# A two-layer trunk: windowed mixing, then stick-breaking attention over normalised heads

A Trainium2 kernel in Tile, and a series of changes to it. Each change is traced through the code, then its result is given.

The sequence of 2048 rows is handled in four chunks of 512, with most matmul operands split into a high and a low F32R half. In the first part a list of steps runs 16 layer steps per chunk and, after each odd chunk, 21 `run_block` steps that form q, k and v for a couple of chunks. `run_block` calls `tick()` once per row tile; `later` and the first-in, first-out `lag` queue use those ticks to issue `normed` and `finish`, which turn the heads and write `qd` and `kd` in DRAM. The second part loads these tiles, multiplies q by k on the Tensor engine, takes a Sigmoid on the Scalar engine and a running product on the Vector engine, and then does the output projections. Semaphores are generated from the order of tile accesses in the code, and slots of each tag are handed out in the order of first writes.

## The inputs

The reference program's inputs, by name, type and shape:

~~~text
x: float32 [1, 2048, 1024]
p: float32 [2, 1, 2048, 256]
a_norm: float32 [1, 1024]
a_w_in: float32 [1, 1024, 2048]
a_w_group: float32 [1, 4, 256, 256]
a_scale: float32 [1, 1024]
a_w_out: float32 [1, 1024, 1024]
kv_norm: float32 [1024]
w_kv: float32 [1024, 2048]
k_norm: float32 [64]
b_norm: float32 [1, 1024]
b_w_in: float32 [1, 1024, 2048]
b_q_norm: float32 [1, 64]
b_w_out: float32 [1, 1024, 1024]
ple_w: float32 [2, 256, 1024]
ple_gate_w: float32 [2, 1024, 1024]
~~~

## The kernel

This version passes the check below. Parts that the changes do not touch are left out, as marked.

~~~python
from contextlib import ExitStack
import concourse.bass as bass
import concourse.tile as tile
from concourse import mybir
from concourse._compat import with_exitstack
from concourse.masks import make_identity
F32 = mybir.dt.float32
F32R = mybir.dt.float32r
AF = mybir.ActivationFunctionType
ALU = mybir.AluOpType
AX = mybir.AxisListType
P = 128
D = 1024
S = 2048
KT = D // P
NH = 16
HD = 64
PLE = 256
W5 = 512
NSUB = S // W5
EPS = 1e-6
WIN = (2, 4, 8, 16)
HALO = 16
def f(ap):
    return ap.bitcast(F32)
@with_exitstack
def trunk_kernel(ctx, tc, x, p, a_norm, a_w_in, a_w_group, a_scale, a_w_out, kv_norm, w_kv,
                 k_norm, b_norm, b_w_in, b_q_norm, b_w_out, ple_w, ple_gate_w, out):
    nc = tc.nc
    V, A, G, T = nc.vector, nc.scalar, nc.gpsimd, nc.tensor
    cp = ctx.enter_context(tc.tile_pool(name="cp", bufs=1))
    dram = ctx.enter_context(tc.tile_pool(name="dram", bufs=1, space=bass.MemoryType.DRAM))
    ident = cp.tile([P, P], F32, name="ident")
    make_identity(nc, ident)
    ones = cp.tile([P, 1], F32, name="ones")
    V.memset(ones, 1.0)
    neghalf = cp.tile([P, 8], F32, name="neghalf")
    V.memset(neghalf, -0.5)
    rcnt = cp.tile([P, 4, HALO], F32, name="rcnt")
# ... lines 40 to 43 left out
    g_a = cp.tile([P, KT], F32, name="g_a")
    gains = cp.tile([P, 3 * KT], F32, name="gains")
    g_s, g_b, g_kv = (gains[:, i * KT : (i + 1) * KT] for i in range(3))
    gqk = cp.tile([P, 1], F32, name="gqk")
    r2all = cp.tile([P, NSUB, 4], F32, name="r2all")
    r2s = [r2all[:, s, :] for s in range(NSUB)]
    x2d = [[dram.tile([P, W5], F32, name=f"x2d{s}_{o}") for o in range(KT)] for s in range(NSUB)]
    x2p = [[dram.tile([P, 2, W5], F32, name=f"x2p{s}_{o}") for o in range(KT)] for s in range(NSUB)]
    zd = [[dram.tile([P, W5], F32, name=f"zd{s}_{o}") for o in range(KT)] for s in range(NSUB)]
    qd = [[dram.tile([P, 2, W5], F32, name=f"qd{s}_{m}") for m in range(NH // 2)] for s in range(NSUB)]
    kd = [[dram.tile([P, 2, W5], F32, name=f"kd{s}_{m}") for m in range(NH // 2)] for s in range(NSUB)]
    vd = [[dram.tile([8, P, 4, P], F32, name=f"vd{s}_{b}") for b in range(2)] for s in range(NSUB)]
    ve = [[dram.tile([4, W5], F32, name=f"ve{s}_{b}") for b in range(2)] for s in range(NSUB)]
    wod = [dram.tile([P, 2, 2, 4, P], F32, name=f"wod{o}") for o in range(KT)]
    wgd = [dram.tile([P, 2, 2, 4, P], F32, name=f"wgd{o}") for o in range(KT)]
    wzd = [dram.tile([P, 2, 2, 4, P], F32, name=f"wzd{o}") for o in range(KT)]
    wld = [dram.tile([P, 2, 2, P], F32, name=f"wld{o}") for o in range(KT)]
    wtd = {(kind, t, k): dram.tile([P, W5], F32, name=f"wt_{kind}{t}_{k}")
           for kind in "qkv" for t in (1, 2, 3, 4) for k in range(4)}
    def rsqrt_mean(out_ap, ss, n, pool, tag):
        w = ss.shape[-1]
        ms = pool.tile([P, w], F32, tag=tag + "ms", name="ms")
        G.tensor_scalar(out=ms, in0=ss, scalar1=1.0 / n, scalar2=EPS, op0=ALU.mult, op1=ALU.add)
        G.tensor_tensor(out=out_ap, in0=ms, in1=neghalf[:, 0:w], op=ALU.pow)
    state = {"w": 0, "first": True, "u": 0, "d": 0}
    split_once = {}
    def load_w(pools, src, kts, c0, n, gain=None, kept=None, stay=lambda ins: ins):
        wpairs = pools
        units = []
        srcr = src.rearrange("(k q) n -> q k n", q=P)
        kk = min(W5 // n, kts)
        for k0 in range(0, kts, kk):
            state["u"] += 1
            pr = wpairs[state["u"] % 2].tile([P, 2, kk, n], F32R, tag="wpair", name="wpair")
            units.append(pr)
            if (kept, c0, k0) in split_once:
                nc.sync.dma_start(out=f(pr), in_=split_once[kept, c0, k0])
                continue
            raw = io.tile([P, kk, n], F32, tag="io", name="wraw")
            (nc.scalar if state["first"] else nc.sync).dma_start(out=raw, in_=srcr[:, k0 : k0 + kk, c0 : c0 + n])
            if gain is None:
                stay(A.copy(out=pr[:, 0], in_=raw))
                state["w"] += 1
                (G if state["w"] % 3 else V).tensor_tensor(out=pr[:, 1], in0=raw, in1=f(pr[:, 0]), op=ALU.subtract)
            else:
                for j in range(kk):
                    g = gain[:, k0 + j : k0 + j + 1]
                    A.activation(out=pr[:, 0, j], in_=raw[:, j], func=AF.Identity, scale=g)
                    V.scalar_tensor_tensor(out=pr[:, 1, j], in0=raw[:, j], scalar=g, in1=f(pr[:, 0, j]),
                                           op0=ALU.mult, op1=ALU.subtract)
            if kept is not None:
                d = split_once[kept, c0, k0] = dram.tile([P, 2, kk, n], F32, name=f"{kept}_{c0}_{k0}")
                nc.sync.dma_start(out=d, in_=f(pr))
        return units
    def load_block(pools, src, base, gain, kind, block):
        wpairs = pools
        units = []
        for k in range(4):
            state["u"] += 1
            pr = wpairs[state["u"] % 2].tile([P, 2, 1, W5], F32R, tag="wpair", name="wpair")
            units.append(pr)
            raw = io.tile([P, W5], F32, tag="io", name="wraw")
            if block in (1, 2, 3, 4):
                nc.sync.dma_start(out=raw, in_=wtd[kind, block, k])
                A.copy(out=pr[:, 0, 0], in_=raw)
                state["w"] += 1
                (G if state["w"] % 2 else V).tensor_tensor(out=pr[:, 1, 0], in0=raw, in1=f(pr[:, 0, 0]),
                                                           op=ALU.subtract)
            else:
                row, half = {"11": (0, 0), "21": (4, 0), "22": (4, 1)}[block]
                col = base + (half ^ (kind == "v")) * W5
                nc.sync.dma_start(out=raw, in_=src[(row + k) * P : (row + k + 1) * P, col : col + W5])
                g = gain[:, row + k : row + k + 1]
                A.activation(out=pr[:, 0, 0], in_=raw, func=AF.Identity, scale=g)
                V.scalar_tensor_tensor(out=pr[:, 1, 0], in0=raw, scalar=g, in1=f(pr[:, 0, 0]),
                                       op0=ALU.mult, op1=ALU.subtract)
        return units
    def wst(units, kt, hl, c0, n=P):
        kk = units[0].shape[2]
        return units[kt // kk][:, hl, kt % kk, c0 : c0 + n]
# ... lines 124 to 135 left out
    io = ctx.enter_context(tc.tile_pool(name="io", bufs=10))
    act = ctx.enter_context(tc.tile_pool(name="act", bufs=22))
    wboth = ctx.enter_context(tc.tile_pool(name="wboth", bufs=6))
    psboth = ctx.enter_context(tc.tile_pool(name="psboth", bufs=2, space=bass.MemoryType.PSUM))
    def pair(nm):
        return act.tile([P, 2, W5], F32R, tag="act", name=nm)
    def load_q(c, h):
        qa = io.tile([P, W5], F32R, tag="io", name="qa")
        qb = io.tile([P, W5], F32R, tag="io", name="qb")
        rows = qd[c][h // 2][h % 2 * HD : (h % 2 + 1) * HD]
        for l in range(2):
            nc.sync.dma_start(out=f(qa)[l * HD : (l + 1) * HD], in_=rows[:, l])
            nc.sync.dma_start(out=f(qb)[(1 - l) * HD : (2 - l) * HD], in_=rows[:, l])
        return qa, qb
    def load_k(kc, h):
        kk = io.tile([P, W5], F32R, tag="io", name="kk")
        rows = kd[kc][h // 2][h % 2 * HD : (h % 2 + 1) * HD]
        for l in range(2):
            nc.sync.dma_start(out=f(kk)[l * HD : (l + 1) * HD], in_=rows[:, l])
        return kk
    def load_v(kc, h):
        vv = io.tile([P, 4, P], F32R, tag="io", name="vv")
        nc.sync.dma_start(out=f(vv), in_=vd[kc][h // 8][h % 8])
        return vv
    def stored(src):
        units = []
        for u in [src[:, 0], src[:, 1]] if len(src.shape) == 5 else [src]:
            pr = wboth.tile([P, 2, u.shape[2], P], F32R, tag="wpair", name="wpair")
            nc.sync.dma_start(out=f(pr), in_=u)
            units.append(pr)
        return units
    early = {"v": [], "s": []}
    with ExitStack() as st:
        wpair = st.enter_context(tc.tile_pool(name="wpair", bufs=6))
        wp = (wpair, wboth)
        t2 = st.enter_context(tc.tile_pool(name="t2", bufs=2))
        psd = st.enter_context(tc.tile_pool(name="psd", bufs=4, space=bass.MemoryType.PSUM))
        pst = st.enter_context(tc.tile_pool(name="pst", bufs=2, space=bass.MemoryType.PSUM))
        def dense():
            state["d"] += 1
            return (psd if state["d"] % 3 else psboth).tile([P, W5], F32, tag="psd", name="psd")
        def turned():
            return pst.tile([P, 4, P], F32, tag="pst", name="pst")
        def tmp(nm):
            return t2.tile([P, W5], F32, tag="tmp", name=nm, bufs=8)
        hp = st.enter_context(tc.tile_pool(name="hp", bufs=1))
        halo = [[hp.tile([P, HALO], F32, name=f"halo{o}_{i}") for i in range(2)] for o in range(KT)]
        for o in range(KT):
            V.memset(halo[o][0], 0.0)
        def bcast(r, nm, rb=None):
            ps = turned()
            for j in range(4):
                ins = T.transpose(ps[:, j, :], r[:, j : j + 1].to_broadcast([P, P]), ident)
                if j == 0:
                    tc.keep_in_program_order(ins)
            if rb is None:
                rb = t2.tile([P, W5], F32, tag="rb", name="rb" + nm, bufs=1)
            A.copy(out=rb, in_=ps.rearrange("q j t -> q (j t)"))
            return rb
        def split(pr, src, lo):
            A.copy(out=pr[:, 0], in_=src)
            lo.tensor_tensor(out=pr[:, 1], in0=src, in1=f(pr[:, 0]), op=ALU.subtract)
        late = []
        def settle():
            while late:
                late.pop(0)()
        chunk = [{"zs": {}, "m": {}, "fold": {}} for _ in range(NSUB)]
        def load_x(s, q):
            xs = chunk[s].setdefault("xs", [])
            xs.append([])
            for jp in range(2):
                xin = io.tile([P, 2, 2 * P], F32, tag="io", name="xin")
                t0 = s * W5 + jp * 2 * P
                ins = nc.sync.dma_start(
                    out=xin, in_=x[0, t0 : t0 + 2 * P, q * 2 * P : (q + 1) * 2 * P].rearrange("(j q) n -> q j n", q=P))
                if s:
                    tc.keep_in_program_order(ins)
                xs[q].append(xin)
        def prep(s):
            stay = (lambda ins: ins) if s else tc.keep_in_program_order
            xs, col = chunk[s]["xs"], chunk[s].setdefault("x", [])
            parts = t2.tile([P, 4, 4], F32, tag="parts", name="parts")
            def squares(q):
                for j in range(4):
                    stay(A.activation(out=tmp("junk")[:, 0 : 2 * P], in_=xs[q][j // 2][:, j % 2, :], func=AF.Square,
                                      accum_out=parts[:, q, j : j + 1]))
            def norm():
                r = t2.tile([P, 4], F32, tag="rx", name="rx")
                s2 = t2.tile([P, 2, 4], F32, tag="s2x", name="s2x")
                ss = t2.tile([P, 4], F32, tag="ssx", name="ssx")
# ... lines 226 to 251 left out
        def load_first(g):
            srcr = a_w_in[0].rearrange("(k q) n -> q k n", q=P)
            wz0["c0"] = D + g * 256
            for q in range(4):
                load_x(0, q)
                raw = (t2.tile([P, 2, 256], F32, tag="t4", name="wraw", bufs=3) if q < 3
                       else io.tile([P, 2, 256], F32, tag="io", name="wraw"))
                (nc.sync if q else nc.scalar).dma_start(out=raw, in_=srcr[:, 2 * q : 2 * q + 2, wz0["c0"] : wz0["c0"] + 256])
                wz0["raw"].append(raw)
        def first_weights(q):
            raw = wz0["raw"][q]
            state["u"] += 1
            pr = wp[state["u"] % 2].tile([P, 2, 2, 256], F32R, tag="wpair", name="wpair")
# ... lines 265 to 271 left out
            def store():
                d = split_once["wi", wz0["c0"], 2 * q] = dram.tile([P, 2, 2, 256], F32, name=f"wz0_{q}")
                nc.sync.dma_start(out=d, in_=f(pr))
# ... lines 275 to 298 left out
                def load(raw=raw, p0=p0):
                    nc.sync.dma_start(
                        out=raw.rearrange("q e (k n) -> q (e k) n", k=2),
                        in_=a_w_in[0].rearrange("(k q) n -> q k n", q=P)[:, p0 : p0 + 4, g * 256 : (g + 1) * 256])
                load()
            return raws, wg
        def fold(g, raws, wg):
# ... lines 306 to 315 left out
            def mapped(i):
# ... lines 317 to 326 left out
                pr = wp[state["u"] % 2].tile([P, 2, 2, 256], F32R, tag="wpair", name="wpair")
# ... lines 328 to 333 left out
                d = split_once["wi", g * 256, 2 * i] = dram.tile([P, 2, 2, 256], F32, name=f"wu_{g}_{i}")
# ... lines 335 to 363 left out
        def run_u(s, g, wu):
# ... lines 365 to 367 left out
            for k in range(2):
                o = 2 * g + k
                ub = t2.tile([P, HALO + W5], F32, tag="ub", name="ub", bufs=2)
# ... lines 371 to 374 left out
                while sh < win:
                    nx = t2.tile([P, HALO + W5], F32, tag="us", name="us", bufs=2)
# ... lines 377 to 383 left out
                if s == 0:
                    t0 = t2.tile([P, HALO], F32, tag="t0", name="t0")
# ... lines 386 to 392 left out
                else:
                    split(pr, po, V)
        def whole(prs, nm, place=None):
            ts = []
            for pr in prs:
                ts.append((place or tmp)(nm))
                G.tensor_tensor(out=ts[-1], in0=f(pr[:, 0]), in1=f(pr[:, 1]), op=ALU.add)
            return ts
# ... lines 401 to 415 left out
        def residual(s, ts, pss2):
            ck = chunk[s]
            for t, ps in zip(ts, pss2):
                V.tensor_tensor(out=t, in0=ps, in1=t, op=ALU.add)
            for t in ts:
                pr = pair("x1")
                split(pr, t, V)
                ck.setdefault("x1", []).append(pr)
        def load_p(s):
            pin = [io.tile([P, 2, PLE], F32, tag="io", name="pin") for _ in range(2)]
            for e in range(2):
                t0 = s * W5 + e * 2 * P
                nc.sync.dma_start(out=pin[e], in_=p[0, 0, t0 : t0 + 2 * P, :].rearrange("(j q) n -> q j n", q=P))
            col = []
            for k in range(2):
                pt = turned()
                for j in range(4):
                    T.transpose(pt[:, j, :], pin[j // 2][:, j % 2, k * P : (k + 1) * P], ident)
                pr = pair("ple")
                split(pr, pt.rearrange("q j t -> q (j t)"), V)
                col.append(pr)
            chunk[s]["p"] = col
        def run_g(s, b, wg, wl):
            ck = chunk[s]
            if b == 0:
                load_p(s)
            ts = whole(ck["x1"][2 * b : 2 * b + 2], "tx2")
            pss2, pls = [dense(), dense()], [dense(), dense()]
            def turning():
                for kt in range(KT):
                    if kt in (3, 6) and s % 2 == 0:
                        next(chunk[s]["nxt"], None)
                    yield
# ... lines 449 to 462 left out
            for k in range(2):
# ... lines 464 to 466 left out
                if o:
                    na = t2.tile([P, W5], F32, tag="acc", name="acc")
# ... lines 469 to 471 left out
        def norm2(s):
            ck = chunk[s]
            if "r2" not in ck:
                ps = turned()
                for j in range(4):
                    T.matmul(ps[:, 0, j : j + 1], ck["acc"][:, j * P : (j + 1) * P], ones, start=True, stop=True)
                ss = t2.tile([P, 4], F32, tag="ssx", name="ss2")
                A.copy(out=ss, in_=ps[:, 0, 0:4])
                rsqrt_mean(r2s[s], ss, D, t2, "x")
                ck["r2"] = r2s[s]
        def rj(s, j):
            return chunk[s]["r2"][:, j : j + 1]
        def out_tile(kind, s, b, j):
            if kind == "v" and s == NSUB - 1 and b:
                both = f(pair("vl"))
                chunk[s].setdefault("vl", {})[j] = both[:, 1]
                return both[:, 0]
            return t2.tile([P, W5], F32, tag="tmp", name="vr" if kind == "v" else "qs", bufs=8)
        couple = [{"banks": {}, "sums": {}, "next": {}} for _ in range(NSUB // 2)]
        clock, todo, lag = [0], [], []
        def later(k, fn):
            todo.append((clock[0] + k, fn))
        def tick():
            clock[0] += 1
            for item in [t for t in todo if t[0] <= clock[0]]:
                todo.remove(item)
                item[1]()
            if lag and lag[0][0] <= clock[0]:
                lag.pop(0)[1]()
        def load_left(e, name, ks):
            cp_ = couple[e // 2]
            for k in ks:
                pr = pair(name)
                src = x2p[e + 1][4 + k] if name == "a22" else x2p[e][k + (4 if name == "a12" else 0)]
                nc.sync.dma_start(out=f(pr), in_=src)
                cp_.setdefault(name, []).append(pr)
        def fetch(s, o):
            t = io.tile([P, W5], F32, tag="io", name="xsum")
            nc.sync.dma_start(out=t, in_=x2d[s][o])
            return t
        def put(e, name, t, lo):
            pr = pair(name)
            split(pr, t, lo)
            couple[e // 2].setdefault(name, []).append(pr)
        def sum12(e, k):
            a21, a22, a11 = fetch(e + 1, k), fetch(e + 1, 4 + k), fetch(e, k)
            G.tensor_tensor(out=a22, in0=a21, in1=a22, op=ALU.add)
            put(e, "s1", a22, V)
            V.tensor_tensor(out=a11, in0=a22, in1=a11, op=ALU.subtract)
            put(e, "s2", a11, G)
        def sum4(e, k):
            s2, a12 = couple[e // 2]["s2"][k], fetch(e, 4 + k)
            G.tensor_tensor(out=a12, in0=a12, in1=f(s2[:, 0]), op=ALU.subtract)
            V.tensor_tensor(out=a12, in0=a12, in1=f(s2[:, 1]), op=ALU.subtract)
            put(e, "s4", a12, G)
        def sum3(e, k):
            a11, a21 = fetch(e, k), fetch(e + 1, k)
            G.tensor_tensor(out=a11, in0=a11, in1=a21, op=ALU.subtract)
            put(e, "s3", a11, V)
        def run_block(e, kind, block, ws):
# ... lines 532 to 535 left out
            for i in range(4):
# ... lines 537 to 551 left out
                elif block == 2:
                    V.tensor_tensor(out=sums[i], in0=ps, in1=sums[i], op=ALU.add)
                elif block == 1:
                    V.tensor_tensor(out=nexts[i], in0=ps, in1=sums[i], op=ALU.add)
                elif block == "21":
                    final(kind, e, first, i, ps, None)
                elif block == "22":
                    final(kind, e, second, i, ps, sums[i])
                elif block == 3:
                    final(kind, e + 1, second, i, ps, nexts[i])
                else:
                    final(kind, e + 1, first, i, ps, sums[i])
                if kind != "q" and block in (3, 4) and i % 2 and "nxt" in chunk[e + 1]:
                    next(chunk[e + 1]["nxt"], None)
                tick()
        def final(kind, s, b, j, ps, more):
            t = out_tile(kind, s, b, j)
            r2 = r2s[s][:, j : j + 1]
            if kind == "v":
                if more is None:
                    A.activation(out=t, in_=ps, func=AF.Identity, scale=r2)
                else:
                    V.tensor_tensor(out=t, in0=ps, in1=more, op=ALU.add)
                    A.activation(out=t, in_=t, func=AF.Identity, scale=r2)
                later(1, lambda: values(s, b, j, t))
                return
            if more is None:
                A.copy(out=t, in_=ps)
            else:
                V.tensor_tensor(out=t, in0=ps, in1=more, op=ALU.add)
            keyed(s, kind, b, j, t, r2)
        def values(s, b, j, vr):
            last = s == NSUB - 1 and b
            queue = nc.sync if last else nc.scalar
            vrs, parts = chunk[s].setdefault(("vr", b), {}), chunk[s].setdefault(("vs", b), {})
            vr8 = vr.rearrange("q (h d) -> q h d", d=HD)
            if last:
                vs = chunk[s]["vl"][j]
            else:
                nth[0] += 1
                vs = t2.tile([P, W5], F32, tag=("qn", "ub", "us")[nth[0] % 3], name="vs", bufs=2)
            vrs[j], parts[j] = vr, vs
            queue.dma_start(out=ve[s][b][j : j + 1], in_=vr[P - 1 : P])
            def rows(stay=lambda ins: ins):
                for lo, hi in ((0, 112), (112, P - 1)):
                    stay(queue.dma_start(out=vs[lo + 1 : hi + 1], in_=vr[lo:hi]))
            def first(j, stay=lambda ins: ins):
                vs = parts[j]
                if j:
                    stay(queue.dma_start(out=vs[0:1], in_=vrs[j - 1][P - 1 : P]))
                elif s:
                    stay(queue.dma_start(out=vs[0:1], in_=ve[s - 1][b][3:4]))
                else:
                    V.memset(vs[0:1], 0.0)
            if last:
                early["s"].append((j, lambda: (rows(tc.keep_in_program_order), first(j, tc.keep_in_program_order))))
                early["v"].append((j, lambda: differences(s, b, j, vr8, vs.rearrange("q (h d) -> q h d", d=HD))))
                return
            rows()
            for i in (j, j + 1):
                if i in parts and (not i or i - 1 in vrs):
                    first(i)
                    both = [a[i].rearrange("q (h d) -> q h d", d=HD) for a in (vrs, parts)]
                    late.append(lambda i=i, both=both: differences(s, b, i, *both))
            while len(late) > 2:
                late.pop(0)()
        def differences(s, b, j, vr, vs):
            if s == NSUB - 1 and b:
                stay = tc.keep_in_program_order
                vv = pair("vv").rearrange("q e (g n) -> q (e g) n", n=2 * HD).rearrange("q h (e d) -> q h e d", d=HD)
            else:
                stay = lambda ins: ins
                vv = t2.tile([P, 8, 2, HD], F32R, tag="t4", name="vv", bufs=3)
            stay(G.tensor_tensor(out=vs, in0=vs, in1=vr, op=ALU.subtract))
            stay(A.copy(out=vv[:, :, 0, :], in_=vs))
            stay(V.tensor_tensor(out=vv[:, :, 1, :], in0=vs, in1=f(vv[:, :, 0, :]), op=ALU.subtract))
            stay(nc.sync.dma_start(
                out=vd[s][b][:, :, j, :].rearrange("h q n -> q h n"), in_=f(vv).rearrange("q h e d -> q h (e d)")))
        def keyed(s, kind, b, j, qs, scale):
            qs = qs.rearrange("q (h d) -> q h d", d=HD)
            sq = t2.tile([P, 8, HD], F32, tag="tmp", name="sqq", bufs=8)
            A.activation(out=sq, in_=qs, func=AF.Square, scale=scale)
            ss = t2.tile([P, 8], F32, tag="ssq", name="ssq", bufs=4)
            V.tensor_reduce(out=ss, in_=sq, op=ALU.add, axis=AX.X)
            rq = t2.tile([P, 8], F32, tag="rq", name="rq", bufs=6)
            rsqrt_mean(rq, ss, HD, t2, "q")
            G.tensor_scalar(out=rq, in0=rq, scalar1=scale, scalar2=None, op0=ALU.mult)
            later(4, lambda: normed(s, kind, b, j, qs, rq))
        nth = [0]
        def normed(s, kind, b, j, qs, rq):
            nth[0] += 1
            qn = t2.tile([P, 8, HD], F32, tag=("qn", "ub", "us")[nth[0] % 3], name="qn", bufs=2)
            wide = rq.unsqueeze(2).to_broadcast([P, 8, HD])
            tc.keep_in_program_order(V.tensor_tensor(out=qn, in0=qs, in1=wide, op=ALU.mult))
            rows = chunk[s].setdefault((kind, b), {})
            rows[j] = qn
            if j % 2 == 0:
                return
            def finish(m):
                pt = turned()
                for i in range(4):
                    ins = T.transpose(
                        pt[:, i, :],
                        rows[j - 1 + i % 2][:, 2 * (m + i // 2) : 2 * (m + i // 2) + 2, :].rearrange("q h d -> q (h d)"),
                        ident)
                    if i == 0:
                        tc.keep_in_program_order(ins)
                pt = pt.rearrange("q j t -> q (j t)")
                hl = t2.tile([P, 2, W5], F32R, tag="t4", name="hl", bufs=3)
                if kind == "k":
                    split(hl, pt, V)
                else:
                    A.activation(out=hl[:, 0], in_=pt, func=AF.Identity, scale=gqk)
                    V.scalar_tensor_tensor(out=hl[:, 1], in0=pt, scalar=gqk, in1=f(hl[:, 0]),
                                           op0=ALU.mult, op1=ALU.subtract)
                dst = kd if kind == "k" else qd
                for e in range(2):
                    nc.sync.dma_start(out=dst[s][4 * b + m + e][:, :, (j - 1) * P : (j + 1) * P],
                                      in_=f(hl)[:, :, e * 2 * P : (e + 1) * 2 * P])
            for m in (0, 2):
                lag.append((clock[0] + 2, lambda m=m: finish(m)))
        def turn_rows(dst, rows):
            n = rows.shape[0]
            pt = turned()
            T.transpose(pt[:, 0, :n], rows, ident[:n, :n])
            return A.copy(out=dst, in_=pt[:, 0, :n])
        def load_gains(vs, dst):
            rows = t2.tile([len(vs) * KT, P], F32, tag="grow", name="grow", bufs=1)
            for i, v in enumerate(vs):
                (nc.scalar if state["first"] else nc.sync).dma_start(
                    out=rows[i * KT : (i + 1) * KT], in_=v.rearrange("(k q) -> k q", q=P))
            return turn_rows(dst, rows)
        def load_head_gains():
            rows = t2.tile([2, P], F32, tag="hrow", name="hrow", bufs=1)
            for i, v in enumerate((k_norm, b_q_norm[0])):
                for e in range(2):
                    nc.sync.dma_start(out=rows[i : i + 1, e * HD : (e + 1) * HD], in_=v.rearrange("(o d) -> o d", o=1))
            gs = t2.tile([P, 2], F32, tag="gs", name="gs", bufs=1)
            turn_rows(gs, rows)
            V.scalar_tensor_tensor(out=gqk, in0=gs[:, 1:2], scalar=HD ** -0.5, in1=gs[:, 0:1],
                                   op0=ALU.mult, op1=ALU.mult)
        steps = []
        for s in range(NSUB):
            for g in (3, 2, 1, 0):
                def load(g=g, s=s, z=0):
                    if not s and z and g < 3:
                        chunk[0]["fold"][g] = load_fold(g)
                    if not s and not z:
                        return (None,)
                    return (load_w(wp, a_w_in[0], KT, z * D + g * 256, 256, g_a, "wi"),)
# ... lines 702 to 710 left out
            if s % 2 == 0:
                continue
            for blocks in (("11", "21"), (2,), (1, "22"), (3, 4)):
                for kind, wsrc, base, gain in (("q", b_w_in[0], 0, g_b), ("k", w_kv, 0, g_kv), ("v", w_kv, D, g_kv)):
                    for block in blocks:
                        def load(wsrc=wsrc, base=base, gain=gain, kind=kind, block=block):
                            return (load_block(wp, wsrc, base, gain, kind, block),)
                        steps.append((load, lambda *w, e=s - 1, kind=kind, block=block: run_block(e, kind, block, *w)))
        def combine(kind, src, base, gain, k):
            half = []
            for row in (k, 4 + k):
                raw = f(t2.tile([P, 2, W5], F32R, tag="t4", name="craw", bufs=3))
                nc.sync.dma_start(out=raw.rearrange("q e n -> q (e n)"), in_=src[row * P : (row + 1) * P, base : base + D])
                g = gain[:, row : row + 1]
                A.activation(out=raw, in_=raw, func=AF.Identity, scale=g)
                half.append(raw)
            (b11, b12), (b21, b22) = ((h[:, kind == "v"], h[:, kind != "v"]) for h in half)
# ... lines 728 to 734 left out
        def keep(src, kts, k0, o, dst, gain=None):
            raw = io.tile([P, kts, P], F32, tag="io", name="kraw")
            nc.sync.dma_start(out=raw, in_=src.rearrange("(k q) n -> q k n", q=P)[:, k0 : k0 + kts, o * P : (o + 1) * P])
            pr = t2.tile([P, 2, kts, P], F32R, tag="t4", name="kpair", bufs=3)
# ... lines 739 to 748 left out
        for o in range(KT):
            for i in range(2):
                kept.append(lambda o=o, i=i: keep(b_w_in[0], 4, 4 * i, 8 + o, wzd[o][:, i], g_b))
                kept.append(lambda o=o, i=i: keep(b_w_out[0], 4, 4 * i, o, wod[o][:, i]))
                kept.append(lambda o=o, i=i: keep(ple_gate_w[1], 4, 4 * i, o, wgd[o][:, i]))
            kept.append(lambda o=o: keep(ple_w[1], 2, 0, o, wld[o]))
        combos = [lambda kind=kind, src=src, base=base, gain=gain, k=k: combine(kind, src, base, gain, k)
                  for kind, src, base, gain in (("q", b_w_in[0], 0, g_b), ("k", w_kv, 0, g_kv), ("v", w_kv, D, g_kv))
                  for k in range(4)]
        aside = {}
        for i, combo in enumerate(combos):
            aside[i // 8, 8 + i % 8] = [combo]
        places = [(1, i) for i in range(12, 16)] + [(1, 16 + i) for i in range(1, 21)]
        places += [(s, i) for s in (2, 3) for i in range(8, 16)] + [(3, 16 + i) for i in range(1, 17)]
        for place, fn in zip(places, kept):
            aside[place] = [fn]
        assert len(places) == len(kept)
        turned_gain = load_gains([a_norm[0]], g_a)
        load_first(3)
        chunk[0]["fold"][3] = load_fold(3)
        tc.keep_in_program_order(turned_gain)
        state["first"] = False
        ready = [(None,)]
        place = [(s, n) for s in range(NSUB) for n in range(37 if s % 2 else 16)]
        for i, (_, run) in enumerate(steps):
            s, step = place[i]
            n = step - 16
            if n in (1, 2, 3, 4):
                sum12(s - 1, n - 1)
            if n in (6, 7):
                sum4(s - 1, 2 * n - 12)
# ... lines 780 to 787 left out
            if s % 2 and step in (13, 14):
                load_left(s - 1, "a11", (2 * step - 26, 2 * step - 25))
            if s % 2 and step in (15, 16):
                load_left(s - 1, "a12", (2 * step - 30, 2 * step - 29))
            if s == NSUB - 1 and n in (18, 19, 20):
                for o in (2 * n - 36, 2 * n - 35):
                    pr = pair("xz")
                    nc.sync.dma_start(out=f(pr), in_=x2p[s][o])
                    chunk[s].setdefault("xz", []).append(pr)
            if s % 2:
                quarter = n - 15
            else:
                quarter = step - 10
            if s + 1 < NSUB and 0 <= quarter < 4:
                load_x(s + 1, quarter)
                if "nxt" not in chunk[s]:
                    chunk[s]["nxt"] = prep(s + 1)
            ahead_of = 3 if step >= 14 and s % 2 else 2
            while len(ready) < ahead_of and i + len(ready) < len(steps):
                ready.append(steps[i + len(ready)][0]())
            if i + 1 == len(steps):
                early["q"] = load_q(NSUB - 1, 0)
                lag.append((clock[0], lambda: early.update(k=[load_k(NSUB - 1, 0), load_k(NSUB - 2, 0)])))
                early["w"] = stored(wzd[0])
            run(*ready.pop(0))
            if not i:
                load_gains([a_scale[0], b_norm[0], kv_norm], gains)
                load_head_gains()
            if n == 1 or s % 2 and not step:
                norm2(s - (not step))
            for fn in aside.pop((s, step), []):
                fn()
        assert not aside
        while todo or lag:
            tick()
        early["v"] = [fn for _, fn in sorted(early["v"], key=lambda a: a[0])]
        early["s"] = [fn for _, fn in sorted(early["s"], key=lambda a: a[0])]
        settle()
    with ExitStack() as st:
        kap = st.enter_context(tc.tile_pool(name="kap", bufs=1))
        ppool = st.enter_context(tc.tile_pool(name="ppool", bufs=12))
        t2 = st.enter_context(tc.tile_pool(name="s2", bufs=2))
        psa = st.enter_context(tc.tile_pool(name="psa", bufs=2, space=bass.MemoryType.PSUM))
        pso = st.enter_context(tc.tile_pool(name="pso", bufs=2, space=bass.MemoryType.PSUM))
        psl = st.enter_context(tc.tile_pool(name="psl", bufs=2, space=bass.MemoryType.PSUM))
        NK = 4
        kaps = [kap.tile([P, W5], F32, name=f"kap{i}") for i in range(NK)]
        zeros = kap.tile([P, 1], F32, name="zeros")
        V.memset(zeros, 0.0)
        ahead = kap.tile([P, W5], F32, name="ahead")
# ... lines 838 to 841 left out
        due, now, tail = [], [0], [0]
        def soon(k, fn):
            if tail[0]:
                fn()
# ... lines 846 to 848 left out
            def force():
                if item in due:
                    due.remove(item)
                    fn()
            return force
        def settle(n=None):
            while due and (n is None or min(due, key=lambda d: d[0])[0] <= n):
                item = min(due, key=lambda d: d[0])
                due.remove(item)
                item[2]()
        def stay(ins):
            return ins if tail[0] else tc.keep_in_program_order(ins)
        def load_ends(c):
            raw = t2.tile([8, W5], F32, tag="tmp", name="ends", bufs=4)
            for b in range(2):
                nc.sync.dma_start(out=raw[4 * b : 4 * b + 4], in_=ve[c][b])
            def turned():
                pt = psa.tile([P, 4, 8], F32, tag="psa", name="psae")
                for m in range(4):
                    T.transpose(pt[:, m, :], raw[:, m * P : (m + 1) * P], ident[0:8, 0:8])
                en = t2.tile([P, NH // 2, 4], F32, tag="en", name="en")
                A.copy(out=en.rearrange("q (b m) j -> q m b j", b=2), in_=pt.rearrange("q m (b j) -> q m b j", b=2))
                ends[c] = en
            return turned
        def front(st, j):
            w = (j + 1) * P if st["diag"] else W5
            r0 = W5 - w
            ps = psl.tile([P, W5], F32, tag="psl", name="psl")
            qs = slice(j * P, (j + 1) * P)
            (qa, qb), kk = st["q"], st["k"]
            T.matmul(ps[:, :w], qa[:, qs], kk[:, :w], start=True, stop=False)
            T.matmul(ps[:, :w], qb[:, qs], kk[:, :w], start=False, stop=True)
            kp = kaps[kcount[0] % NK]
            kcount[0] += 1
            A.activation(out=kp[:, r0:], in_=ps[:, :w], func=AF.Sigmoid, scale=-1.0)
            def scan():
                pp = ppool.tile([P, W5], F32, tag="pp", name="pp")
                if st["diag"]:
                    V.tensor_tensor_scan(out=pp[:, r0:][:, ::-1], data0=kp[:, r0:][:, ::-1],
                                         data1=ahead[:, r0:][:, ::-1], initial=1.0, op0=ALU.mult, op1=ALU.max)
                else:
                    V.tensor_tensor_scan(out=pp[:, ::-1], data0=kp[:, ::-1], data1=zeros.to_broadcast([P, W5]),
                                         initial=st["carry"][j], op0=ALU.mult, op1=ALU.add)
                st["carry"][j] = pp[:, r0 : r0 + 1]
                st["a"].append((pp, r0))
            return scan
        def turn(st, kt):
            j0 = kt if st["diag"] else 0
            pt = psa.tile([P, W5], F32, tag="psa", name="psa")
# ... lines 898 to 905 left out
        def gather(st, kt):
            cs = slice((kt if st["diag"] else 0) * P, W5)
            if st["diag"] and kt == 0:
                st["o"].append(pso.tile([P, W5], F32, tag="pso", name="pso"))
# ... lines 910 to 912 left out
            if st["last"] and kt == 3:
                half, os, c, h2 = st["h"] % 2, st["os"], st["c"], st["h"] // 2
                mine, other = slice(half * HD, (half + 1) * HD), slice((1 - half) * HD, (2 - half) * HD)
                def gated():
                    zt = t2.tile([P, W5], F32, tag="zt", name="zt", bufs=1)
# ... lines 918 to 928 left out
        def dense():
            if tail[0] and tail[0] % 4:
                tail[0] += 1
                return psl.tile([P, W5], F32, tag="psl", name="psdt")
            if tail[0]:
                tail[0] += 1
            return psboth.tile([P, W5], F32, tag="psd", name="psd")
# ... lines 936 to 944 left out
        def pair_up(c):
            if len(ogs[c]) < len(outs[c]):
                os = outs[c][len(ogs[c])]
                pr = pair("og")
                stay(A.copy(out=pr[:, 0], in_=os))
                soon(1, lambda: V.tensor_tensor(out=pr[:, 1], in0=os, in1=f(pr[:, 0]), op=ALU.subtract))
                ogs[c].append(pr)
        def gate_z(c):
# ... lines 953 to 957 left out
            ps = (psl if "w" in early else psa).tile([P, 4, P], F32, tag="psl" if "w" in early else "psa", name="psar")
            for j in range(4):
                T.transpose(ps[:, j, :], r2s[c][:, j : j + 1].to_broadcast([P, P]), ident)
            rb = kap.tile([P, W5], F32, tag="rb", name="rb")
            A.copy(out=rb, in_=ps.rearrange("q j t -> q (j t)"))
            for o in range(KT):
# ... lines 964 to 966 left out
                zr = t2.tile([P, W5], F32, tag="tmp", name="zr", bufs=4)
                V.tensor_tensor(out=zr, in0=ps, in1=rb, op=ALU.mult)
                def silu(o=o, zr=zr):
                    sg = t2.tile([P, W5], F32, tag="tmp", name="sgz", bufs=4)
                    stay(A.activation(out=sg, in_=zr, func=AF.Sigmoid))
                    G.tensor_tensor(out=zr, in0=zr, in1=sg, op=ALU.mult)
                    nc.sync.dma_start(out=zd[c][o], in_=zr)
# ... lines 974 to 976 left out
        POSTZ = 8 * 24
        POST = 8 * 24 + 8 * 31 + 2
        def post(c):
            pin = t2.tile([P, 4, PLE], F32, tag="pin", name="pin", bufs=1)
# ... lines 981 to 985 left out
            for o in range(KT):
                wo = stored(wod[o])
                xr = t2.tile([P, W5], F32, tag="tmp", name="xr", bufs=4)
# ... lines 989 to 993 left out
                def halves(pr=pr, xr=xr):
                    stay(A.copy(out=pr[:, 0], in_=xr))
                    G.tensor_tensor(out=pr[:, 1], in0=xr, in1=f(pr[:, 0]), op=ALU.subtract)
# ... lines 997 to 999 left out
            for k in range(2):
                pt = psa.tile([P, W5], F32, tag="psa", name="psap")
# ... lines 1002 to 1010 left out
            for o in range(KT):
# ... lines 1012 to 1015 left out
                sg = t2.tile([P, W5], F32, tag="tmp", name="sg", bufs=4)
# ... lines 1017 to 1023 left out
                def finish(o=o, sg=sg, summed=summed):
                    summed()
                    pt = psa.tile([P, 4, P], F32, tag="psa", name="psao")
                    for j in range(4):
                        T.transpose(pt[:, j, :], sg[:, j * P : (j + 1) * P], ident)
                    ot = t2.tile([P, 4, P], F32, tag="ot", name="ot", bufs=1)
                    A.copy(out=ot, in_=pt)
                    nc.sync.dma_start(
                        out=out[0, c * W5 : (c + 1) * W5, o * P : (o + 1) * P].rearrange("(t q) n -> q t n", q=P),
                        in_=ot)
# ... lines 1034 to 1041 left out
        def beside(c):
            if c < NSUB - 1:
                yield from post(c + 1)
                return
            for cz in range(c, -1, -1):
                yield from gate_z(cz)
# ... lines 1048 to 1055 left out
        LAG_T, LAG_G = 6, 8
        AHEAD = 4
# ... lines 1058 to 1060 left out
        def begin(i):
            c, h, kc = slots[i]
            if kc == c:
                if h == 1:
                    early["ends"] = load_ends(c)
                os = head["os"] if h % 2 else t2.tile([P, W5], F32, tag="os", name="os", bufs=9)
# ... lines 1067 to 1117 left out
_INS = ['x', 'p', 'a_norm', 'a_w_in', 'a_w_group', 'a_scale', 'a_w_out', 'kv_norm', 'w_kv', 'k_norm',
        'b_norm', 'b_w_in', 'b_q_norm', 'b_w_out', 'ple_w', 'ple_gate_w']
_OUTS = [((1, 2048, 1024), 'float32')]
def kernel(**inputs):
# ... lines 1122 to 1128 left out
    for name in _INS:
        a = _np.ascontiguousarray(inputs[name])
        arrays[f"in_{name}_dram"] = a
        args.append(nc.dram_tensor(f"in_{name}_dram", a.shape, _mybir.dt.from_np(a.dtype), kind="ExternalInput").ap())
    for i, (shape, dtype) in enumerate(_OUTS):
        dt = _mybir.dt.from_np(_np.dtype(dtype))
        args.append(nc.dram_tensor(f"out_{i}_dram", shape, dt, kind="ExternalOutput").ap())
# ... lines 1136 to 1141 left out
~~~

## The check

Each version is built for the chip and then run in the instruction-level simulator with its race detector on. The run must end, and the outputs must be finite and agree with the reference within bounds. A version can fail by a data race (a PSUM bank conflict among them), a semaphore race, a deadlock, NaN or inf, wrong values, a read of memory that it has not written, or a refusal by the build. The simulator fills memory that was never written with NaN and refuses most reads of bytes that still belong to an earlier tile. Tile gives a tile its slot at its first write; tiles of one tag take their slots in the order in which the code first writes them, while other ready work may be reordered; a deadlock over slots is found when the kernel is built.

## Change 1, to the kernel above

~~~diff
--- before.py
+++ after.py
@@ -45,6 +45,7 @@
     gains = cp.tile([P, 3 * KT], F32, name="gains")
     g_s, g_b, g_kv = (gains[:, i * KT : (i + 1) * KT] for i in range(3))
     gqk = cp.tile([P, 1], F32, name="gqk")
+    qscale = cp.tile([P, NSUB * 4, NH], F32, name="qscale")
     r2all = cp.tile([P, NSUB, 4], F32, name="r2all")
     r2s = [r2all[:, s, :] for s in range(NSUB)]
     x2d = [[dram.tile([P, W5], F32, name=f"x2d{s}_{o}") for o in range(KT)] for s in range(NSUB)]
@@ -421,12 +422,13 @@
                 pr = pair("x1")
                 split(pr, t, V)
                 ck.setdefault("x1", []).append(pr)
-        def load_p(s):
-            pin = [io.tile([P, 2, PLE], F32, tag="io", name="pin") for _ in range(2)]
+        def fetch_p(s):
+            chunk[s]["pin"] = pin = [io.tile([P, 2, PLE], F32, tag="io", name="pin") for _ in range(2)]
             for e in range(2):
                 t0 = s * W5 + e * 2 * P
                 nc.sync.dma_start(out=pin[e], in_=p[0, 0, t0 : t0 + 2 * P, :].rearrange("(j q) n -> q j n", q=P))
-            col = []
+        def load_p(s):
+            pin, col = chunk[s].pop("pin"), []
             for k in range(2):
                 pt = turned()
                 for j in range(4):
@@ -635,6 +637,11 @@
             V.tensor_reduce(out=ss, in_=sq, op=ALU.add, axis=AX.X)
             rq = t2.tile([P, 8], F32, tag="rq", name="rq", bufs=6)
             rsqrt_mean(rq, ss, HD, t2, "q")
+            if kind == "q":
+                G.tensor_scalar(out=qscale[:, 4 * s + j, 8 * b : 8 * b + 8], in0=rq, scalar1=scale, scalar2=-1.0,
+                                op0=ALU.mult, op1=ALU.mult)
+                turn_heads(s, kind, b, j, qs)
+                return
             G.tensor_scalar(out=rq, in0=rq, scalar1=scale, scalar2=None, op0=ALU.mult)
             later(4, lambda: normed(s, kind, b, j, qs, rq))
         nth = [0]
@@ -643,8 +650,10 @@
             qn = t2.tile([P, 8, HD], F32, tag=("qn", "ub", "us")[nth[0] % 3], name="qn", bufs=2)
             wide = rq.unsqueeze(2).to_broadcast([P, 8, HD])
             tc.keep_in_program_order(V.tensor_tensor(out=qn, in0=qs, in1=wide, op=ALU.mult))
+            turn_heads(s, kind, b, j, qn)
+        def turn_heads(s, kind, b, j, rows_j):
             rows = chunk[s].setdefault((kind, b), {})
-            rows[j] = qn
+            rows[j] = rows_j
             if j % 2 == 0:
                 return
             def finish(m):
@@ -668,6 +677,11 @@
                 for e in range(2):
                     nc.sync.dma_start(out=dst[s][4 * b + m + e][:, :, (j - 1) * P : (j + 1) * P],
                                       in_=f(hl)[:, :, e * 2 * P : (e + 1) * 2 * P])
+                if s == NSUB - 1 and not b and j == 3 and not m:
+                    if kind == "q":
+                        early["q"] = load_q(s, 0)
+                    else:
+                        early["k"] = [load_k(s, 0), load_k(s - 1, 0)]
             for m in (0, 2):
                 lag.append((clock[0] + 2, lambda m=m: finish(m)))
         def turn_rows(dst, rows):
@@ -688,7 +702,7 @@
                     nc.sync.dma_start(out=rows[i : i + 1, e * HD : (e + 1) * HD], in_=v.rearrange("(o d) -> o d", o=1))
             gs = t2.tile([P, 2], F32, tag="gs", name="gs", bufs=1)
             turn_rows(gs, rows)
-            V.scalar_tensor_tensor(out=gqk, in0=gs[:, 1:2], scalar=HD ** -0.5, in1=gs[:, 0:1],
+            V.scalar_tensor_tensor(out=gqk, in0=gs[:, 1:2], scalar=-(HD ** -0.5), in1=gs[:, 0:1],
                                    op0=ALU.mult, op1=ALU.mult)
         steps = []
         for s in range(NSUB):
@@ -757,11 +771,11 @@
                   for k in range(4)]
         aside = {}
         for i, combo in enumerate(combos):
-            aside[i // 8, 8 + i % 8] = [combo]
-        places = [(1, i) for i in range(12, 16)] + [(1, 16 + i) for i in range(1, 21)]
-        places += [(s, i) for s in (2, 3) for i in range(8, 16)] + [(3, 16 + i) for i in range(1, 17)]
+            aside[i // 4 and 1, 8 + (i % 4 if i < 4 else i - 4)] = [combo]
+        places = [(1, 16 + i) for i in range(1, 21)] + [(s, i) for s in (2, 3) for i in (8, 9, 9, 10, 10, 11, 11, 12, 13, 14)]
+        places += [(3, 16 + i) for i in range(1, 17)]
         for place, fn in zip(places, kept):
-            aside[place] = [fn]
+            aside.setdefault(place, []).append(fn)
         assert len(places) == len(kept)
         turned_gain = load_gains([a_norm[0]], g_a)
         load_first(3)
@@ -773,6 +787,8 @@
         for i, (_, run) in enumerate(steps):
             s, step = place[i]
             n = step - 16
+            if step == 10:
+                fetch_p(s)
             if n in (1, 2, 3, 4):
                 sum12(s - 1, n - 1)
             if n in (6, 7):
@@ -797,7 +813,7 @@
             if s % 2:
                 quarter = n - 15
             else:
-                quarter = step - 10
+                quarter = step - 11
             if s + 1 < NSUB and 0 <= quarter < 4:
                 load_x(s + 1, quarter)
                 if "nxt" not in chunk[s]:
@@ -880,7 +896,7 @@
             T.matmul(ps[:, :w], qb[:, qs], kk[:, :w], start=False, stop=True)
             kp = kaps[kcount[0] % NK]
             kcount[0] += 1
-            A.activation(out=kp[:, r0:], in_=ps[:, :w], func=AF.Sigmoid, scale=-1.0)
+            A.activation(out=kp[:, r0:], in_=ps[:, :w], func=AF.Sigmoid, scale=qscale[:, 4 * st["c"] + j, st["h"] : st["h"] + 1])
             def scan():
                 pp = ppool.tile([P, W5], F32, tag="pp", name="pp")
                 if st["diag"]:
~~~

The change moves the query heads' norm factor from a multiply in normed into a qscale scale on front's Sigmoid, negates gqk, issues early q and k loads from finish, and re-times load_p, load_x and the aside work. Two things are to be checked: whether the signs of gqk and qscale together give Sigmoid of the negated logit, and whether un-normalised qs tiles keep their tmp slots until finish reads them.

`finish` scales both halves of a query's `hl` by `gqk`, which now carries `-(HD ** -0.5)`. Let z be the true logit and r = rq · `scale`, which is positive. The two matmuls in `front` then leave -z / r in `ps`. `keyed` fills `qscale` with `scalar2=-1.0`, so it holds -r. The Sigmoid receives (-r)(-z / r) = +z. The old code had one minus sign, `scale=-1.0`; here there are two and they cancel. For every head and row `kp` is the complement of the factor that `scan` should multiply along the keys.

Count ticks from the start of a query block. `finish(0)` and `finish(2)` for j = 1 run at ticks 3 and 4, so at i = 3 four `qs` and one `sqq` are live. `while len(late) > 2` parks two `vr` more: 7 of 8 `tmp` slots, which holds. The loads added to `finish` follow the j = 3 write and read written columns. Nothing stops the kernel, Sigmoid stays between 0 and 1, and the outputs are finite but wrong.

Verdict: it gives wrong values.

Result: the version gave wrong values.

~~~text
output 0 (1, 2048, 1024): relative error 9.686e-01 (under 2e-2 is asked for); farthest at (0, 1962, 785): -60.73988723754883 for 44.06880187988281
~~~

## Change 2, to the kernel above

~~~diff
--- before.py
+++ after.py
@@ -688,7 +688,7 @@
                     nc.sync.dma_start(out=rows[i : i + 1, e * HD : (e + 1) * HD], in_=v.rearrange("(o d) -> o d", o=1))
             gs = t2.tile([P, 2], F32, tag="gs", name="gs", bufs=1)
             turn_rows(gs, rows)
-            V.scalar_tensor_tensor(out=gqk, in0=gs[:, 1:2], scalar=HD ** -0.5, in1=gs[:, 0:1],
+            V.scalar_tensor_tensor(out=gqk, in0=gs[:, 1:2], scalar=-(HD ** -0.5), in1=gs[:, 0:1],
                                    op0=ALU.mult, op1=ALU.mult)
         steps = []
         for s in range(NSUB):
@@ -711,7 +711,7 @@
             if s % 2 == 0:
                 continue
             for blocks in (("11", "21"), (2,), (1, "22"), (3, 4)):
-                for kind, wsrc, base, gain in (("q", b_w_in[0], 0, g_b), ("k", w_kv, 0, g_kv), ("v", w_kv, D, g_kv)):
+                for kind, wsrc, base, gain in (("k", w_kv, 0, g_kv), ("q", b_w_in[0], 0, g_b), ("v", w_kv, D, g_kv)):
                     for block in blocks:
                         def load(wsrc=wsrc, base=base, gain=gain, kind=kind, block=block):
                             return (load_block(wp, wsrc, base, gain, kind, block),)
~~~

The change gives gqk a negative head-dimension factor and runs each group of blocks in the order k, q, v instead of q, k, v. Two things are to be checked: whether the sign in gqk and the scale=-1.0 of front's Sigmoid together still give the negated logit, and whether every finish write to qd[NSUB - 1][0] is issued before load_q reads it at the last step.

`gqk` multiplies both halves of a query's `hl` in `finish`, so with its new sign `ps` in `front` holds -z, where z is the logit. The Sigmoid there still has `scale=-1.0` and would receive +z. That is a fault of values, which shows only when outputs are compared at the end.

Block "21" uses weight half 0 and passes `first`, so for q `first` is b = 0, and in chunk 3 block 4 produces that half. Count ticks from the start of the last group, now k3, k4, q3, q4, v3, v4, four ticks each. q4 reaches i = 3 at clock 15, `later(4, ...)` runs `normed` at tick 19, and `finish(0)` is due at 21. v4, the last step, starts at clock 20, and `load_q(NSUB - 1, 0)` is called before it runs.

By then `finish(0)` for j = 1 has written columns 0:256 of `qd[NSUB - 1][0]`. Columns 256:512 have no earlier write to wait on, so the load copies memory never written, which is NaN, before any attention step.

Verdict: it produces NaN or inf.

Result: the version produced NaN or inf.

~~~text
NonfiniteError: qd3_0_224 has 16384 nan elements, 50%
~~~

## Change 3, to the kernel above

~~~diff
--- before.py
+++ after.py
@@ -807,7 +807,7 @@
                 ready.append(steps[i + len(ready)][0]())
             if i + 1 == len(steps):
                 early["q"] = load_q(NSUB - 1, 0)
-                lag.append((clock[0], lambda: early.update(k=[load_k(NSUB - 1, 0), load_k(NSUB - 2, 0)])))
+                early["k"] = [load_k(NSUB - 1, 0), load_k(NSUB - 2, 0)]
                 early["w"] = stored(wzd[0])
             run(*ready.pop(0))
             if not i:
~~~

The change calls load_k for the first attention tiles directly at the last step, instead of through an entry appended to lag. Two things are to be checked: whether the finish calls that write all columns of kd[NSUB - 1][0] have been issued before load_k reads it, and whether the io slots taken at this point leave the remaining io tiles able to get theirs.

`kd[NSUB - 1][0]` is filled by two calls of `finish(0)` with b = 0: j = 1 writes columns 0:256 and j = 3 writes 256:512. Block "21" uses weight half 0 and passes `first`, so for keys `first` is b = 0, and in chunk 3 block 4 produces it. Count ticks from the start of the last group, q3, q4, k3, k4, v3, v4, four ticks each. k4 reaches i = 3 at clock 15, `later(4, ...)` runs `normed` at tick 19, and its `finish(0)` enters `lag` due at 21. The last step, v4, starts at clock 20, and the direct `load_k` stands before `run(*ready.pop(0))`.

The j = 1 entry was popped at tick 19; the j = 3 entry still waits in `lag`. The load therefore has no earlier write of columns 256:512 to wait on, and reads half a tile of memory never written: NaN.

The `io` slots are no obstacle. `qa`, `qb` and two `kk` take four of ten, and no `load_block` remains to be called.

Verdict: it produces NaN or inf.

Result: the version produced NaN or inf.

~~~text
NonfiniteError: kd3_0_256 has 16384 nan elements, 50%
~~~

## Change 4, to the kernel above

~~~diff
--- before.py
+++ after.py
@@ -45,6 +45,7 @@
     gains = cp.tile([P, 3 * KT], F32, name="gains")
     g_s, g_b, g_kv = (gains[:, i * KT : (i + 1) * KT] for i in range(3))
     gqk = cp.tile([P, 1], F32, name="gqk")
+    qscale = cp.tile([P, NSUB * 4, NH], F32, name="qscale")
     r2all = cp.tile([P, NSUB, 4], F32, name="r2all")
     r2s = [r2all[:, s, :] for s in range(NSUB)]
     x2d = [[dram.tile([P, W5], F32, name=f"x2d{s}_{o}") for o in range(KT)] for s in range(NSUB)]
@@ -421,12 +422,13 @@
                 pr = pair("x1")
                 split(pr, t, V)
                 ck.setdefault("x1", []).append(pr)
-        def load_p(s):
-            pin = [io.tile([P, 2, PLE], F32, tag="io", name="pin") for _ in range(2)]
+        def fetch_p(s):
+            chunk[s]["pin"] = pin = [io.tile([P, 2, PLE], F32, tag="io", name="pin") for _ in range(2)]
             for e in range(2):
                 t0 = s * W5 + e * 2 * P
                 nc.sync.dma_start(out=pin[e], in_=p[0, 0, t0 : t0 + 2 * P, :].rearrange("(j q) n -> q j n", q=P))
-            col = []
+        def load_p(s):
+            pin, col = chunk[s].pop("pin"), []
             for k in range(2):
                 pt = turned()
                 for j in range(4):
@@ -635,6 +637,11 @@
             V.tensor_reduce(out=ss, in_=sq, op=ALU.add, axis=AX.X)
             rq = t2.tile([P, 8], F32, tag="rq", name="rq", bufs=6)
             rsqrt_mean(rq, ss, HD, t2, "q")
+            if kind == "q":
+                G.tensor_scalar(out=qscale[:, 4 * s + j, 8 * b : 8 * b + 8], in0=rq, scalar1=scale, scalar2=-1.0,
+                                op0=ALU.mult, op1=ALU.mult)
+                turn_heads(s, kind, b, j, qs)
+                return
             G.tensor_scalar(out=rq, in0=rq, scalar1=scale, scalar2=None, op0=ALU.mult)
             later(4, lambda: normed(s, kind, b, j, qs, rq))
         nth = [0]
@@ -643,8 +650,10 @@
             qn = t2.tile([P, 8, HD], F32, tag=("qn", "ub", "us")[nth[0] % 3], name="qn", bufs=2)
             wide = rq.unsqueeze(2).to_broadcast([P, 8, HD])
             tc.keep_in_program_order(V.tensor_tensor(out=qn, in0=qs, in1=wide, op=ALU.mult))
+            turn_heads(s, kind, b, j, qn)
+        def turn_heads(s, kind, b, j, rows_j):
             rows = chunk[s].setdefault((kind, b), {})
-            rows[j] = qn
+            rows[j] = rows_j
             if j % 2 == 0:
                 return
             def finish(m):
@@ -757,11 +766,11 @@
                   for k in range(4)]
         aside = {}
         for i, combo in enumerate(combos):
-            aside[i // 8, 8 + i % 8] = [combo]
-        places = [(1, i) for i in range(12, 16)] + [(1, 16 + i) for i in range(1, 21)]
-        places += [(s, i) for s in (2, 3) for i in range(8, 16)] + [(3, 16 + i) for i in range(1, 17)]
+            aside[i // 4 and 1, 8 + (i % 4 if i < 4 else i - 4)] = [combo]
+        places = [(1, 16 + i) for i in range(1, 21)] + [(s, i) for s in (2, 3) for i in (8, 9, 9, 10, 10, 11, 11, 12, 13, 14)]
+        places += [(3, 16 + i) for i in range(1, 17)]
         for place, fn in zip(places, kept):
-            aside[place] = [fn]
+            aside.setdefault(place, []).append(fn)
         assert len(places) == len(kept)
         turned_gain = load_gains([a_norm[0]], g_a)
         load_first(3)
@@ -773,6 +782,8 @@
         for i, (_, run) in enumerate(steps):
             s, step = place[i]
             n = step - 16
+            if step == 10:
+                fetch_p(s)
             if n in (1, 2, 3, 4):
                 sum12(s - 1, n - 1)
             if n in (6, 7):
@@ -797,7 +808,7 @@
             if s % 2:
                 quarter = n - 15
             else:
-                quarter = step - 10
+                quarter = step - 11
             if s + 1 < NSUB and 0 <= quarter < 4:
                 load_x(s + 1, quarter)
                 if "nxt" not in chunk[s]:
@@ -880,7 +891,7 @@
             T.matmul(ps[:, :w], qb[:, qs], kk[:, :w], start=False, stop=True)
             kp = kaps[kcount[0] % NK]
             kcount[0] += 1
-            A.activation(out=kp[:, r0:], in_=ps[:, :w], func=AF.Sigmoid, scale=-1.0)
+            A.activation(out=kp[:, r0:], in_=ps[:, :w], func=AF.Sigmoid, scale=qscale[:, 4 * st["c"] + j, st["h"] : st["h"] + 1])
             def scan():
                 pp = ppool.tile([P, W5], F32, tag="pp", name="pp")
                 if st["diag"]:
~~~

The change replaces the query's multiply in normed by a per-row, per-head qscale used as the scale of front's Sigmoid, splits fetch_p from load_p, and re-times load_x and the aside work. Two things are to be checked: whether qscale holds the negated factor for exactly the row tile and head that front indexes, and whether qs tiles held until finish leave the tmp tag enough slots.

`keyed` writes `qscale[:, 4 * s + j, 8 * b : 8 * b + 8]`: for row tile j of chunk s, eight heads of -(rq · `scale`), one value per row. Blocks "21", "22", 3 and 4 finish both halves of both chunks of a couple, so all 16 row tiles by 16 heads are written. `front` uses `qa[:, qs]` as the stationary operand, so partition p of `ps` is row p of tile j in chunk `st["c"]`, and it reads column `4 * st["c"] + j`, head `st["h"]`. The Trainium skill's page "ScalarE: Activation LUTs" allows such a per-partition scale. The factor is constant along keys and `gqk` keeps its sign, so the Sigmoid still sees the negated logit.

Count ticks from the start of a query block. `finish(0)` and `finish(2)` for j = 1 run at ticks 3 and 4, so at i = 3 four `qs` and one `sqq` are live. The old `later(4, ...)` also held four plus one. With two `vr` parked in `late`, 7 of 8 `tmp` slots are taken, and in the order of the code every release precedes the write that needs it. `pin` takes two `io` slots at step 10, before the `xin` tiles of step 11 on, and the transposes that free them read no `xin`. `places` still has 20 + 2 · 10 + 16 = 56 entries for the 56 of `kept`.

Verdict: it passes the check.

Result: the version passed the check.

## Change 5, on top of change 4

~~~diff
--- before.py
+++ after.py
@@ -178,7 +178,7 @@
         def turned():
             return pst.tile([P, 4, P], F32, tag="pst", name="pst")
         def tmp(nm):
-            return t2.tile([P, W5], F32, tag="tmp", name=nm, bufs=8)
+            return t2.tile([P, W5], F32, tag="tmp", name=nm, bufs=10)
         hp = st.enter_context(tc.tile_pool(name="hp", bufs=1))
         halo = [[hp.tile([P, HALO], F32, name=f"halo{o}_{i}") for i in range(2)] for o in range(KT)]
         for o in range(KT):
@@ -488,7 +488,12 @@
                 both = f(pair("vl"))
                 chunk[s].setdefault("vl", {})[j] = both[:, 1]
                 return both[:, 0]
-            return t2.tile([P, W5], F32, tag="tmp", name="vr" if kind == "v" else "qs", bufs=8)
+            return cell("vr" if kind == "v" else "qs")
+        def cell(nm):
+            nth[0] += 1
+            tag = ("tmp", "tmp", "ub", "tmp", "tmp", "us", "tmp")[nth[0] % 7]
+            return t2.tile([P, W5], F32, tag=tag, name=nm, bufs=10 if tag == "tmp" else 2)
+        nth = [0]
         couple = [{"banks": {}, "sums": {}, "next": {}} for _ in range(NSUB // 2)]
         clock, todo, lag = [0], [], []
         def later(k, fn):
@@ -563,7 +568,7 @@
                     final(kind, e + 1, second, i, ps, nexts[i])
                 else:
                     final(kind, e + 1, first, i, ps, sums[i])
-                if kind != "q" and block in (3, 4) and i % 2 and "nxt" in chunk[e + 1]:
+                if kind != "k" and block in (3, 4) and i % 2 and "nxt" in chunk[e + 1]:
                     next(chunk[e + 1]["nxt"], None)
                 tick()
         def final(kind, s, b, j, ps, more):
@@ -590,8 +595,7 @@
             if last:
                 vs = chunk[s]["vl"][j]
             else:
-                nth[0] += 1
-                vs = t2.tile([P, W5], F32, tag=("qn", "ub", "us")[nth[0] % 3], name="vs", bufs=2)
+                vs = cell("vs")
             vrs[j], parts[j] = vr, vs
             queue.dma_start(out=ve[s][b][j : j + 1], in_=vr[P - 1 : P])
             def rows(stay=lambda ins: ins):
@@ -631,11 +635,11 @@
                 out=vd[s][b][:, :, j, :].rearrange("h q n -> q h n"), in_=f(vv).rearrange("q h e d -> q h (e d)")))
         def keyed(s, kind, b, j, qs, scale):
             qs = qs.rearrange("q (h d) -> q h d", d=HD)
-            sq = t2.tile([P, 8, HD], F32, tag="tmp", name="sqq", bufs=8)
+            sq = cell("sqq").rearrange("q (h d) -> q h d", d=HD)
             A.activation(out=sq, in_=qs, func=AF.Square, scale=scale)
-            ss = t2.tile([P, 8], F32, tag="ssq", name="ssq", bufs=4)
+            ss = t2.tile([P, 8], F32, tag="ssq", name="ssq", bufs=8)
             V.tensor_reduce(out=ss, in_=sq, op=ALU.add, axis=AX.X)
-            rq = t2.tile([P, 8], F32, tag="rq", name="rq", bufs=6)
+            rq = t2.tile([P, 8], F32, tag="rq", name="rq", bufs=10)
             rsqrt_mean(rq, ss, HD, t2, "q")
             if kind == "q":
                 G.tensor_scalar(out=qscale[:, 4 * s + j, 8 * b : 8 * b + 8], in0=rq, scalar1=scale, scalar2=-1.0,
@@ -643,14 +647,11 @@
                 turn_heads(s, kind, b, j, qs)
                 return
             G.tensor_scalar(out=rq, in0=rq, scalar1=scale, scalar2=None, op0=ALU.mult)
-            later(4, lambda: normed(s, kind, b, j, qs, rq))
-        nth = [0]
-        def normed(s, kind, b, j, qs, rq):
-            nth[0] += 1
-            qn = t2.tile([P, 8, HD], F32, tag=("qn", "ub", "us")[nth[0] % 3], name="qn", bufs=2)
-            wide = rq.unsqueeze(2).to_broadcast([P, 8, HD])
-            tc.keep_in_program_order(V.tensor_tensor(out=qn, in0=qs, in1=wide, op=ALU.mult))
-            turn_heads(s, kind, b, j, qn)
+            def normed():
+                wide = rq.unsqueeze(2).to_broadcast([P, 8, HD])
+                tc.keep_in_program_order(V.tensor_tensor(out=qs, in0=qs, in1=wide, op=ALU.mult))
+                turn_heads(s, kind, b, j, qs)
+            later(6, normed)
         def turn_heads(s, kind, b, j, rows_j):
             rows = chunk[s].setdefault((kind, b), {})
             rows[j] = rows_j
@@ -677,6 +678,11 @@
                 for e in range(2):
                     nc.sync.dma_start(out=dst[s][4 * b + m + e][:, :, (j - 1) * P : (j + 1) * P],
                                       in_=f(hl)[:, :, e * 2 * P : (e + 1) * 2 * P])
+                if s == NSUB - 1 and not b and j == 3 and not m:
+                    if kind == "q":
+                        early["q"] = load_q(s, 0)
+                    else:
+                        early["k"] = [load_k(s, 0), load_k(s - 1, 0)]
             for m in (0, 2):
                 lag.append((clock[0] + 2, lambda m=m: finish(m)))
         def turn_rows(dst, rows):
@@ -720,7 +726,7 @@
             if s % 2 == 0:
                 continue
             for blocks in (("11", "21"), (2,), (1, "22"), (3, 4)):
-                for kind, wsrc, base, gain in (("q", b_w_in[0], 0, g_b), ("k", w_kv, 0, g_kv), ("v", w_kv, D, g_kv)):
+                for kind, wsrc, base, gain in (("k", w_kv, 0, g_kv), ("q", b_w_in[0], 0, g_b), ("v", w_kv, D, g_kv)):
                     for block in blocks:
                         def load(wsrc=wsrc, base=base, gain=gain, kind=kind, block=block):
                             return (load_block(wp, wsrc, base, gain, kind, block),)
@@ -766,7 +772,7 @@
                   for k in range(4)]
         aside = {}
         for i, combo in enumerate(combos):
-            aside[i // 4 and 1, 8 + (i % 4 if i < 4 else i - 4)] = [combo]
+            aside[i // 6, (8, 9, 10, 12, 13, 14)[i % 6]] = [combo]
         places = [(1, 16 + i) for i in range(1, 21)] + [(s, i) for s in (2, 3) for i in (8, 9, 9, 10, 10, 11, 11, 12, 13, 14)]
         places += [(3, 16 + i) for i in range(1, 17)]
         for place, fn in zip(places, kept):
@@ -817,14 +823,12 @@
             while len(ready) < ahead_of and i + len(ready) < len(steps):
                 ready.append(steps[i + len(ready)][0]())
             if i + 1 == len(steps):
-                early["q"] = load_q(NSUB - 1, 0)
-                lag.append((clock[0], lambda: early.update(k=[load_k(NSUB - 1, 0), load_k(NSUB - 2, 0)])))
                 early["w"] = stored(wzd[0])
             run(*ready.pop(0))
             if not i:
                 load_gains([a_scale[0], b_norm[0], kv_norm], gains)
                 load_head_gains()
-            if n == 1 or s % 2 and not step:
+            if n == 8 or s % 2 and not step:
                 norm2(s - (not step))
             for fn in aside.pop((s, step), []):
                 fn()
~~~

The change draws vr, qs, vs and sqq tiles from a rotating cell over tmp, ub and us, normalises keys in place after six ticks, runs k before q, issues early loads from finish, and moves norm2 and combos. Two things are to be checked: whether the shared slots free in first-write order without a circular wait, and whether load_q and load_k follow every finish write they read.

Up to k4 of the second couple, each i of a block that ends in `final` draws two cells, 8 per block. Twelve such blocks of the first couple and five of the second give 136. In v "22" the `vs` of i = 2 is draw 142, in k3 the `qs` of i = 2 is 149, and in k4 the `sqq` of i = 1 is 156. All leave 2 modulo 7: tag `ub`, two slots.

Count ticks from k3. That `sqq` comes at clock 5. `vs` is parked in `late` until v3's first `values` at tick 17, and its `vv` takes a `t4` slot after the `hl` tiles of k4's j = 1 at ticks 15 and 16. Those need `rq`, computed from this `sqq`. `qs` is freed by `finish` after its `normed` at tick 8, a multiply under `tc.keep_in_program_order`, behind the `V.tensor_reduce` that reads this `sqq`. Both slots wait on the tile that waits for them.

The early loads are sound: they stand inside `finish(0)` for j = 3, after its writes and those of j = 1.

Verdict: it deadlocks.

Result: the version deadlocked.

~~~text
DeadlockException: Deadlock detected!
Tile sqq_12423 (needed by I-12424, InstActivation from kernel.py::639) is waiting for a slot of tag 'ub' of pool 't2' (bufs=2); all of that tag's slots are held by qs_12325, vs_12195.
Tile wpair_12962 (needed by I-12963, InstDMACopy from kernel.py::165) is waiting for a slot of tag 'wpair' (without tag= or offset=, a tile's tag is its name) of pool 'wboth' (bufs=6); all of that tag's slots are held by wpair_12366, wpair_12376, wpair_12487, wpair_12497, wpair_12651, wpair_12661.
Tile psd_12880 (needed by I-12881, InstMatmult from kernel.py::549) is waiting for a slot of tag 'psd' (without tag= or offset=, a tile's tag is its name) of pool 'psd' (bufs=4); all of that tag's slots are held by psd_12507, psd_12542, psd_12612, psd_12808.
[cut]
~~~

## Change 6, on top of change 4

~~~diff
--- before.py
+++ after.py
@@ -720,7 +720,7 @@
             if s % 2 == 0:
                 continue
             for blocks in (("11", "21"), (2,), (1, "22"), (3, 4)):
-                for kind, wsrc, base, gain in (("q", b_w_in[0], 0, g_b), ("k", w_kv, 0, g_kv), ("v", w_kv, D, g_kv)):
+                for kind, wsrc, base, gain in (("k", w_kv, 0, g_kv), ("q", b_w_in[0], 0, g_b), ("v", w_kv, D, g_kv)):
                     for block in blocks:
                         def load(wsrc=wsrc, base=base, gain=gain, kind=kind, block=block):
                             return (load_block(wp, wsrc, base, gain, kind, block),)
@@ -766,9 +766,10 @@
                   for k in range(4)]
         aside = {}
         for i, combo in enumerate(combos):
-            aside[i // 4 and 1, 8 + (i % 4 if i < 4 else i - 4)] = [combo]
-        places = [(1, 16 + i) for i in range(1, 21)] + [(s, i) for s in (2, 3) for i in (8, 9, 9, 10, 10, 11, 11, 12, 13, 14)]
-        places += [(3, 16 + i) for i in range(1, 17)]
+            aside[i // 6, (8, 9, 10, 12, 13, 14)[i % 6]] = [combo]
+        places = [(s, i) for s in (2, 3) for i in (8, 9, 9, 10, 10, 11, 11, 12, 13, 14)]
+        for s in (1, 3):
+            places += [(s, 16 + i) for i in range(1, 13) for _ in range(2 - i % 2)]
         for place, fn in zip(places, kept):
             aside.setdefault(place, []).append(fn)
         assert len(places) == len(kept)
~~~

The change runs each group of blocks in the order k, q, v and redistributes the combine and keep calls over other steps. Two things are to be checked: whether the lag queue has issued every finish write to qd[NSUB - 1][0] before load_q reads it at the last step, and whether the new places cover all of kept at steps that exist, ahead of the readers of its buffers.

In the version it starts from, a query's `keyed` calls `turn_heads` at once, while keys wait in `later(4, ...)`; `tick` pops one `lag` entry. Count ticks from the start of the last group, now k3, k4, q3, q4, v3, v4. Entries enter in pairs (m = 0, 2), in the order k3 j = 1, k3 j = 3, k4 j = 1, q3 j = 1, k4 j = 3, q3 j = 3, q4 j = 1, q4 j = 3. The first is due at 7, so the pairs leave at 7–8, 9–10 and so on: q4 j = 1 at 19–20, q4 j = 3 at 21–22.

q4 passes `first`, the weight half 0 of block "21", so it fills `qd[NSUB - 1][0]`. v4 starts at clock 20 with `load_q` before it. Columns 256:512, written by `finish(0)` for j = 3, are read while still unwritten: NaN.

The places hold. `kept` has 8 · 7 = 56 entries; `places` has 20 + 2 · 18 = 56, ending at step 28 of 37, before `stored(wzd[0])`.

Verdict: it produces NaN or inf.

Result: the version produced NaN or inf.

~~~text
NonfiniteError: qd3_0_225 has 16384 nan elements, 50%
~~~
